# A change to a kernel

A Trainium2 kernel in raw Bass. Each change is traced through the code before it is run; then its result is given, and at the end why.

## The inputs

From the reference program:

~~~python
D_MODEL = 1024
BATCH = 1
SEQ = 256
DEPTH = 1
N_HEADS = 8
QK_NOPE_DIM = 64
QK_ROPE_DIM = 32
V_HEAD_DIM = 64
Q_LORA_RANK = 256
KV_LORA_RANK = 128
ATTN_WIDTH = N_HEADS * V_HEAD_DIM
CONV_WIDTH = 512
CONV_K = 3
N_BRANCH = 2
BRANCH_WIDTH = 512
D_FF = 2816
N_SUB = 3
ROPE_THETA = 10000.0
Q_BLOCK = 128
EPS = 1e-6
IN_COLS = Q_LORA_RANK + KV_LORA_RANK + QK_ROPE_DIM + 3 * CONV_WIDTH + N_BRANCH * D_MODEL
GRID_W = 64
HEAD_DIM_A = 128
N_Q_HEADS_A = 8
N_KV_HEADS_A = 2
HEAD_DIM_B = 64
N_HEADS_PER_DIL = 4
DIL_PAIRS = ((128, 1), (512, 4), (2048, 16))
N_HEADS_B = N_HEADS_PER_DIL * len(DIL_PAIRS)
BAND_BLOCK = 64
N_REL_BUCKETS = 32
REL_MAX_DIST = 1024
D_FF_2 = 4 * D_MODEL
D_PLE = 256
NORM_EPS = 1e-6
NEG_INF = -1e30
SPLIT_SIZES = (
    N_Q_HEADS_A * HEAD_DIM_A,
    N_KV_HEADS_A * HEAD_DIM_A,
    N_KV_HEADS_A * HEAD_DIM_A,
    N_HEADS_B * HEAD_DIM_B,
    N_HEADS_B * HEAD_DIM_B,
    N_HEADS_B * HEAD_DIM_B,
    D_MODEL,
    D_MODEL,
)
def setup_inputs(seed=0):
    out = dict(first_inputs(seed))
    for name, value in second_inputs(seed + 1).items():
        if name != "x":
            out[name + "_2"] = value
    return out
def setup_inputs(seed=0):
    import zlib
    import numpy as np
    out = dict(_drawn_inputs(seed))
    spreads = {}
    factors = {'b_ada': 2.871,
     'q_a_norm': 8.0,
     'kv_a_norm': 8.0,
     'q_norm_nope': 8.0,
     'k_norm_nope': 8.0,
     'q_norm_rope': 8.0,
     'k_norm_rope': 8.0,
     'norm_mix_g_2': 7.644,
     'b_gate_2': 21.684,
     'q_norm_g_2': 8.0,
     'k_norm_g_2': 8.0,
     'norm_ple_g_2': 200.0,
     'norm_mlp_g_2': 5.835,
     'p_2': 3.428,
     'w_ple_gate_2': 4.888,
     'w_ple_2': 3.437}
    for name, (base, spread) in spreads.items():
        noise = np.random.default_rng([zlib.crc32(name.encode()), seed]).standard_normal(out[name].shape)
        drawn = base * np.exp(spread * noise) if base else spread * noise
        out[name] = __import__('jax').numpy.asarray(drawn.astype(out[name].dtype))
    for name, factor in factors.items():
        out[name] = (out[name] * factor).astype(out[name].dtype)
    return out
~~~

## The kernel

This version passes the check below. Parts that the changes do not touch are left out, as marked.

~~~python
from contextlib import ExitStack
import numpy as np
import concourse.bass as bass
from concourse import mybir
from concourse.alu_op_type import AluOpType as ALU
F32, F32R, I32, BF16 = mybir.dt.float32, mybir.dt.float32r, mybir.dt.int32, mybir.dt.bfloat16
FN = mybir.ActivationFunctionType
AXIS = mybir.AxisListType
NR, NS = 4, 4
U = 2048
D, T, NF, NH1 = 1024, 256, 8, 22
EPS = 1e-6
# ... lines 13 to 101 left out
    out, at = {}, 0
# ... lines 103 to 110 left out
def perm(ap):
    return ap.rearrange("p (n a) -> p a n", a=4)
# ... lines 113 to 120 left out
    def then_inc(self, signal, n):
        if self.ins is not None:
            self.ins.then_inc(signal.sem, n)
# ... lines 124 to 126 left out
    def wait_ge(self, signal, value):
        if self.passed.get(signal.name, 0) < value:
            self.passed[signal.name] = value
            if self.e is not None:
                self.e.wait_ge(signal.sem, value)
# ... lines 132 to 151 left out
    def dma_start(self, o, i):
        return Issued(self.e and self.e.dma_start(o, i))
class Turn:
    def __init__(self, ap, before):
        self.ap, self.before = ap, before
# ... lines 157 to 176 left out
class Memory:
    def __init__(self, nc, ctx, wts, xt, c_in, pos, cols_in, rows_in, cons_in, cons2_in, relb, pT, scratch, out):
# ... lines 179 to 181 left out
        self.relb, self.pT, self.scratch, self.out = relb, pT, scratch, out
# ... lines 183 to 196 left out
        self.rows = sb("rows", [128, 64])
# ... lines 198 to 204 left out
        self.nst = sb("nst", [128, 3, 2])
        self.finw = sb("finw", [128, 8])
        self.rc = sb("rc", [128, 3, 2])
        self.wqk = sb("wqk", [128, 2])
        self.nf = sb("nf", [128, 2, 4])
        self.nqf = sb("nqf", [128, 2, 8])
        self.kf = sb("kf", [128, 2, 2])
        self.smx = sb("smx", [128, 4, 8])
        self.rt = sb("rt", [128, 4, 2, 32])
        self.posi = sb("posi", [128, 2], I32)
        self.posf = sb("posf", [128, 2])
        self.zb = Ring([Buf(sb(f"zb{i}", [128, 2])[:, :]) for i in range(6)])
        self.tmp = Ring([Buf(sb(f"tmp{i}", [128, 512])[:, :]) for i in range(6)])
        self.tq = Ring([Buf(sb(f"tq{i}", [128, T])[:, :]) for i in range(4)])
        self.banks = [Buf(ctx.enter_context(nc.psum_tensor(f"bank{i}", [128, 512], F32))[:, :]) for i in range(8)]
        self.ident, self.ones = self.kc("ident"), self.kc("ones")
        self.units = unit_list()
        self.widths = [sum(b - a for _, _, a, b in blocks) for _, blocks in self.units]
        self.offs = [128 * sum(self.widths[:i]) for i in range(len(self.units))]
        self.wunits = [i for i, (kind, _) in enumerate(self.units) if kind == "w"]
        self.windex = {i: w for w, i in enumerate(self.wunits)}
        self.semas, self.events = {}, {}
    def sema(self, name):
        if name not in self.semas:
            self.semas[name] = Signal(name, self.ctx.enter_context(self.nc.semaphore(name)))
        return self.semas[name]
    def kc(self, name):
        a, b = OK[name]
        return self.con[:, a:b]
    def cc(self, name, i=0, n=1):
        a = OC[name][0] + i
        return self.cols[:, a:a + n]
    def reg(self, kb, n, dt=None):
        assert kb * 256 + n <= RK * 256
        key = (kb, n, dt)
        if key not in self.regs:
            name = f"R{kb}_{n}" + ("" if dt is None else "r")
            self.regs[key] = self.nc.alloc_sbuf_tensor_at(name, [128, n], dt or F32, offset=self.R0 + kb * 1024)
        return self.regs[key][:, :]
    def pair(self, kb):
        a = self.reg(kb, 2 * T, F32R)
        return a[:, 0:T], a[:, T:2 * T]
    def hk(self, k):
        return self.h[:, 0, k, 0:T], self.h[:, 1, k, 0:T]
    def hk2(self, k):
        return self.h[:, 0, k, :], self.h[:, 1, k, :]
    def half(self, w, p):
        n = self.widths[self.wunits[w]]
        return n * p // 2, n * (p + 1) // 2
    def qnat(self, t):
        return self.reg(28 + 3 * t, 768).rearrange("p (h d) -> p h d", h=8)
    def knat(self, t):
        return self.reg(36 + 3 * t, 768).rearrange("p (h d) -> p h d", h=8)
    def qrs(self):
        return self.reg(56, 512)
    def v1(self, t):
        return self.reg(24 + 2 * t, 512)
    def gates1(self, f):
        return self.reg(42 + 2 * f, 512)
    def kTA(self):
        return self.reg(24, 512).rearrange("p (h n) -> p h n", h=2)
    def qTA(self):
        return self.reg(16, 2048).rearrange("p (h n) -> p h n", h=8)
    def vA(self, t):
        return self.reg(26 + t, 256)
    def KB(self):
        return self.reg(28, 1536).rearrange("p (a n) -> p a n", a=6)
    def QB(self):
        return self.reg(34, 1536).rearrange("p (a n) -> p a n", a=6)
    def vB(self, t):
        return self.reg(40 + 3 * t, 768)
    def axial(self, i):
# ... lines 277 to 284 stand in the diff
    def p_pair(self):
        return self.reg(34, 512, F32R), self.reg(36, 512, F32R)
def by_head(ap):
    return ap.rearrange("p (h d) -> p h d", h=8)
class Program:
    def __init__(self, m, plan, e):
        self.m, self.plan, self.e = m, plan, Engine(e)
        self.own = None
    def up(self, name, *events, by=1):
        s = self.m.sema(name)
        s.n += by
        for ev in events:
            self.m.events[ev] = (name, s.n)
        self.own = s, s.n
        return s, by
    def at(self, *event):
        if event not in self.m.events:
            assert self.e.e is None, event
            return self.m.sema("early"), 0
        name, n = self.m.events[event]
        return self.m.sema(name), n
    def last(self):
        return self.own
    def turn(self, *turns):
        for t in turns:
            for event in t.before:
                self.e.wait_ge(*self.at(*event))
class Plan:
    def __init__(self, m):
        self.m, self.steps = m, []
        self.loads, self.taken, self.w, self.cur, self.used, self.lead = 0, 0, 0, None, 0, 0
        self.pend, self.split, self.hold = [], set(), False
        self.tiles, self.side, self.every, self.later = 0, None, 4, []
        self.first_ffn()
        self.mixer_1()
        self.second_ffn()
        self.mixer_2()
        self.mlp()
        self.ple()
        assert self.w == len(m.wunits) and self.taken == len(m.units)
    def add(self, name, *args):
        self.steps.append((name, args))
    def load(self):
        if self.loads < len(self.m.units):
            self.add("load", self.loads)
            self.loads += 1
    def take_unit(self):
        i = self.taken
        self.taken += 1
        kind, blocks = self.m.units[i]
        if kind == "ada":
            self.pend += [("ada", i, b, n) for b, (_, n, _, _) in enumerate(blocks)]
        else:
            w = self.m.windex[i]
            self.add("hi", i, w)
            self.pend += [("lo", i, w, p) for p in range(2)]
    def fill(self, n=1):
        for _ in range(0 if self.hold else n):
            self.piece()
    def piece(self):
        if self.pend:
            name, i, *a = self.pend.pop(0)
            self.add(name, i, *a)
            if name == "lo":
                self.split.add(tuple(a))
            if not self.pend or self.pend[0][1] != i:
                self.load()
    def flush(self):
        while self.pend:
            self.piece()
    def need(self, n):
        m = self.m
# ... lines 357 to 372 left out
        before = self.tiles
# ... lines 374 to 777 left out
                self.add("bias_table", b)
                done(b, ("bias_table",))
                self.add("bias_store")
        self.add("gcol", 2, 0.5)
        for f, bank in self.down("f2", bk, NH1, "down"):
            self.residual("f2", f, bank, "m2", True)
    def mixer_2(self):
        m = self.m
        B, tmp, tq = m.banks, m.tmp, m.tq
        bk = Ring(B[0:4])
        norm, made = [], []
        def group(name, n):
            b = [bk.take() for _ in range(2)]
            for k in range(8):
                self.mm(n, "natural", name, k, n, b)
                if not norm and k == 3:
                    norm.append(self.x_norm("m2"))
                    self.add("norm_factors")
            return b
        def turned(name, turns, *args):
            b = B[6].take()
            self.add("turn_2", name, b, *args)
            done(turns, ("turn_2", name))
            self.add("turned_2", name, b, *args)
            done(b, ("turned_2", name))
            made.append(name)
        b = group("kA", 512)
        for t in range(2):
            s = tmp.take()
            self.add("kA_square", t, b[t], s)
            self.add("vA_out", t, b[t])
            self.add("kA_sums", t, s)
            done(s, ("kA_sums", t))
        self.add("kA_rsqrt")
        for t in range(2):
            kn = tmp.take()
            self.add("kA_normed", t, b[t], kn)
            done(b[t], ("kA_normed", t))
            ro, ab = tmp.take(), (tmp.take(), tmp.take())
            self.add("kA_rope", t, kn, ro, ab)
            done(kn, ("kA_rope_in", t))
            done(ab[0], ("kA_rope", t))
            done(ab[1], ("kA_rope", t))
            self.in_tiles(TURN_K[0] + TURN_K[1] * t, lambda t=t, ro=ro: turned(("kA", t), ro, ro))
        for g in range(2):
            b = group(("qA", g), 512)
            for t in range(2):
                s, ro = tmp.take(), tmp.take()
                self.add("qA_square", g, t, b[t], s)
                ab = tmp.take(), tmp.take()
                self.add("qA_rope", g, t, b[t], ro, ab)
                done(b[t], ("qA_rope_in", g, t))
                done(ab[0], ("qA_rope", g, t))
                done(ab[1], ("qA_rope", g, t))
                self.add("qA_sums", g, t, s)
                done(s, ("qA_sums", g, t))
                self.in_tiles(TURN_Q[0] + TURN_Q[1] * t,
                              lambda t=t, g=g, ro=ro: turned(("qA", g, t), ro, ro))
            self.add("qA_rsqrt", g)
        p_b, pt_b = {}, {}
        def normalise(name):
            return lambda n: self.add(name, n, p_b[n])
        def turn4(name):
            def turn(n):
                b, p, pt = B[6].take(), p_b.pop(n), tmp.take()
                self.add("turn_p" + name, n, b, p)
                done(p, ("turn_p" + name, n))
                self.add("turned_p" + name, n, b, pt)
                done(b, ("turned_p" + name, n))
                pt_b[n] = pt
            return turn
        def attention_a():
            while len(made) < 6:
                yield
            def scores(h):
                b, s, p = B[4 + h % 2].take(), tmp.take(), tmp.take()
                self.add("scores_A", h, b)
                self.add("scaled_A", h, b, s)
                done(b, ("scaled_A", h))
                self.add("exp_A", h, s, p)
                done(s, ("exp_A", h))
                p_b[h] = p
            def pv(h):
                o, pt = B[7].take(), pt_b.pop(h)
                self.add("pv_A", h, o, pt)
                done(pt, ("pv_A", h))
                self.add("o_hi_A", h, o)
# ... lines 865 to 870 stand in the diff
        for n, what in ((512, "kB0"), (512, "kqB"), (512, "qB0"), (512, "v0"), (256, "v1")):
            b = group(what, n)
            for t in range(2):
                if what in ("v0", "v1"):
                    self.add("vB_out", what, t, b[t])
                    done(b[t], ("vB_out", what, t))
                    continue
                s = tmp.take()
                self.add("B_out", what, t, b[t], s)
                done(b[t], ("B_out", what, t))
                self.in_tiles(TURN_B[0] + TURN_B[1] * t, lambda t=t, what=what, s=s: turned((what, t), s, s))
        self.finish_side()
        self.add("load_bias", 0)
        def attention_b():
            def scores(n):
                if n % 2 == 0:
                    s_b.update({n: B[4].take(), n + 1: B[5].take()})
                    self.add("scores_B", n // 2, s_b[n], s_b[n + 1])
                b, s, p = s_b.pop(n), tmp.take(), tmp.take()
                self.add("biased_B", n, b, s)
                done(b, ("biased_B", n))
# ... lines 892 to 899 stand in the diff
                if s == 0:
                    o_bank[0] = B[7].take()
                if s % 2:
                    pts = [pt_b.pop(n - 1), pt_b.pop(n)]
                    self.add("pv_B", n // 2, o_bank[0], pts)
                    for pt in pts:
                        done(pt, ("pv_B", n // 2))
                if s == 3:
                    self.add("o_hi_B", t, o_bank[0])
                    self.add("o_lo_B", t, o_bank[0])
                    done(o_bank[0], ("o_B", t))
            yield from in_steps(scores, normalise("normal_B"), turn4("B"), pv)
        self.side, self.every = attention_b(), STEP_B
        def gate(bank, f):
            q = tq.take()
            self.add("gate2_in", f, bank, q)
            self.add("gate2_tanh", f, q)
            self.fill()
            return q
        for f in range(8):
            bank = bk.take()
            for k in range(8):
                self.mm(128, "gate_a", f, k, bank)
            for k in range(8):
                self.mm(128, "out_a", f, k, bank)
            q = gate(bank, f)
            self.add("gated_a", f, bank, q)
            done(q, ("gated_a", f))
            done(bank, ("gated_a", f))
        self.finish_side()
        for f in range(8):
            bank = bk.take()
            for k in range(8):
                self.mm(128, "gate_b", f, k, bank)
            for k in range(2):
                self.mm(128, "out_b", f, k, bank)
            q = gate(bank, 8 + f)
            p = tq.take()
            self.add("gated_b", f, bank, q, p)
            done(q, ("gated_b", f))
            done(bank, ("gated_b", f))
            self.add("sum_2", f, p)
            self.add("sum_hi_2", f, p)
            self.fill()
            self.add("sum_lo_2", f, p)
            done(p, ("sum_lo_2", f))
        for f, bank in self.down("m2", bk, 8, "down_2"):
            self.add("residual_2", f, bank)
            done(bank, ("x", "m2", f))
            self.hold = f >= 6
            self.hx("ml", f)
            self.square("ml", f)
            self.hold = False
    def mlp(self):
        m = self.m
        bk, tmp, tq = Ring(m.banks[0:7]), m.tmp, m.tq
        self.add("load_p")
        for half in range(2):
            for f in range(0, 16, 2):
                bank = bk.take()
                for k in range(8):
                    for i in range(2):
                        self.mm(128, "up_3", half, f, k, i, bank)
                a, q = tmp.take(), tmp.take()
                self.add("relu", half, f, bank, a)
                done(bank, ("relu", half, f))
                self.fill()
                self.add("relu_square", half, f, a, q)
                done(a, ("relu_square", half, f))
                self.add("hid2_hi", half, f, q)
                self.fill()
# ... lines 971 to 1035 left out
            if f == 3:
                bk = Ring(B[0:3])
                turned[1][1] = B[3].take()
        turn(6)
        self.token_factor("fi")
        turn(7)
        for i in range(2):
            self.add("final", i, turned)
            self.add("store", i)
        self.add("end")
def in_steps(*stages):
    for n in range(11):
        yield
        for i in (1, 0, 2, 3):
            if 0 <= n - i < 8:
                stages[i](n - i)
class Sync(Program):
    def run(self):
        steps = {"load_c": self.load_c, "load_con": self.load_con, "load_x": self.load_x, "load": self.load,
                 "load_rows": self.load_rows, "load_mask": self.load_mask, "load_tables": self.load_tables,
                 "bias_store": self.bias_store, "load_bias": self.load_bias, "load_p": self.load_p,
                 "store": self.store, "end": self.end}
        for name, args in self.plan.steps:
            if name in steps:
                steps[name](*args)
    def load_c(self):
        m, e = self.m, self.e
        e.dma_start(m.reg(52, 1024)[0:1, :], m.c_in[0:1, :]).then_inc(*self.up("c_in", ("c",), by=16))
    def load_con(self):
        m, e = self.m, self.e
        e.dma_start(m.con[:, :], m.cons_in[:, :]).then_inc(*self.up("con_in", ("con",), by=16))
    def load_x(self):
        m, e = self.m, self.e
        e.dma_start(m.x[:, 0:4, :], m.xt[:, 0:4, :]).then_inc(*self.up("x0_in", ("x_in", 0), by=16))
        e.dma_start(m.x[:, 4:8, :], m.xt[:, 4:8, :]).then_inc(*self.up("x1_in", ("x_in", 1), by=16))
        e.dma_start(m.cols[:, :], m.cols_in[:, :]).then_inc(*self.up("cols_in", ("cols",), by=16))
    def load(self, i):
        m, e = self.m, self.e
        if i >= NR:
            kind, blocks = m.units[i - NR]
            if kind == "ada":
                e.wait_ge(*self.at("ada", blocks[-1][1]))
            else:
                e.wait_ge(*self.at("lo", m.windex[i - NR], 1))
        w = m.widths[i]
        src = m.wts[m.offs[i]:m.offs[i] + 128 * w].rearrange("(p w) -> p w", p=128)
        e.dma_start(m.raw[:, i % NR, 0:w], src).then_inc(*self.up(f"unit{i % NR}_in", ("unit", i), by=16))
    def load_rows(self):
        m, e = self.m, self.e
        e.dma_start(m.rows[:, :], m.rows_in[0:1, 0:64].to_broadcast([128, 64])).then_inc(
            *self.up("rows_in", ("rows",), by=16))
        e.dma_start(m.posi[:, :], m.pos[:, :]).then_inc(*self.up("pos_in", ("pos",), by=16))
    def load_mask(self):
        m, e = self.m, self.e
        e.wait_ge(*self.at("x", "f1", 7))
        e.dma_start(m.reg(34, 256), m.cons2_in[:, 0:256]).then_inc(*self.up("mask_in", ("mask",), by=16))
    def load_tables(self):
        m, e = self.m, self.e
        e.wait_ge(*self.at("merged_lo", 7))
        e.dma_start(m.reg(45, 256), m.cons2_in[:, OK2["axc"][0]:OK2["axc"][1]]).then_inc(
            *self.up("cosines_in", ("cosines",), by=16))
        e.dma_start(m.reg(44, 256), m.cons2_in[:, OK2["axs"][0]:OK2["axs"][1]]).then_inc(
            *self.up("sines_in", ("sines",), by=16))
        e.dma_start(m.reg(53, 256), m.rows_in[0:1, 64:320].to_broadcast([128, 256])).then_inc(
            *self.up("gains_in", ("gains",), by=16))
        e.dma_start(m.reg(46, 1024), m.cons2_in[:, OK2["onehot"][0]:OK2["band"][1]]).then_inc(
            *self.up("onehot_in", ("onehot",), by=16))
        e.dma_start(m.reg(50, 128), m.relb[:, :]).then_inc(*self.up("rel_in", ("rel",), by=16))
    def bias_store(self):
        m, e = self.m, self.e
        dst = m.scratch[:, :].rearrange("h (m w) -> h m w", m=64)[:, :, 0:512]
# ... lines 1107 to 1124 stand in the diff
        e.dma_start(m.reg(32, 512), m.pT[:, :]).then_inc(*self.up("p_in", ("p",), by=16))
    def store(self, i):
        m, e = self.m, self.e
        e.wait_ge(*self.at("final_low", i))
        e.wait_ge(*self.at("final_high", i))
        e.dma_start(m.out[i, :, :], m.reg(8 + 4 * i, 1024)).then_inc(*self.up(f"out{i}_out", ("out", i), by=16))
    def end(self):
        e = self.e
        e.wait_ge(*self.at("out", 0))
        e.wait_ge(*self.at("out", 1))
        e.wait_ge(*self.at("scratch"))
class Tensor(Program):
    def run(self):
        steps = {"spread_c": self.spread_c, "token_sums": self.token_sums, "spread": self.spread, "up": self.up_tile,
                 "up2": self.up2, "down": self.down, "down_1": self.down_1, "down_2": self.down_2,
                 "down_3": self.down_3, "project": self.project, "c_sums": self.c_sums, "queries": self.queries,
                 "keys": self.keys, "turn_heads": self.turn_heads, "scores_1": self.scores_1, "turn_1": self.turn_1,
                 "pv_1": self.pv_1, "branch": self.branch, "bias_table": self.bias_table, "natural": self.natural,
                 "turn_2": self.turn_2, "scores_A": self.scores_a, "turn_pA": self.turn_pa, "pv_A": self.pv_a,
                 "scores_B": self.scores_b, "turn_pB": self.turn_pb, "pv_B": self.pv_b, "gate_a": self.gate_a,
                 "out_a": self.out_a, "gate_b": self.gate_b, "out_b": self.out_b, "up_3": self.up_3,
                 "embed": self.embed, "embed_gate": self.embed_gate, "turn_out": self.turn_out}
        self.w, self.cur, self.used = 0, None, 0
        for name, args in self.plan.steps:
            if name in steps:
                steps[name](*args)
    def weights(self, n):
        m, e = self.m, self.e
        if self.cur is None:
            self.cur, self.used = self.w, 0
        s, a = self.cur % NS, self.used
        width = m.widths[m.wunits[self.cur]]
        for part in range(a * 2 // width, -(-(a + n) * 2 // width)):
            e.wait_ge(*self.at("lo", self.cur, part))
        return m.ring[:, s, 0, a:a + n], m.ring[:, s, 1, a:a + n]
    def went(self, ins, n, *events):
        self.used += n
        if self.used == self.m.widths[self.m.wunits[self.cur]]:
            events += (("used", self.cur),)
            self.cur, self.w = None, self.w + 1
        if events:
            ins.then_inc(*self.up("products", *events))
    def product(self, o, w, x, start, stop):
        e = self.e
        e.matmul(o, w[0], x[0], start, False)
        e.matmul(o, w[0], x[1], False, False)
        return e.matmul(o, w[1], x[0], False, stop)
    def tile(self, o, x, start, stop, *events):
        w = self.weights(128)
        self.went(self.product(o, w, x, start, stop), 128, *events)
    def spread_c(self, i, bank):
        m, e = self.m, self.e
        e.wait_ge(*self.at("c"))
        e.wait_ge(*self.at("con"))
        c = m.reg(52, 1024)[0:1, 512 * i:512 * i + 512]
        e.matmul(bank.ap, m.ones[0:1, :], c, True, True).then_inc(*self.up("c_spread", ("spread_c", i)))
    def token_sums(self, st, bank, sq):
        m, e = self.m, self.e
        self.turn(bank)
        b = bank.ap
        e.wait_ge(*self.at("acc", st, NF - 2))
        for i in range(2):
            e.matmul(b[:, 256 + 2 * i:258 + 2 * i], m.acc[:, 128 * i:128 * (i + 1)], m.ones[:, 0:2], i == 0, False)
        e.wait_ge(*self.at("square", st, 7))
        e.matmul(b[:, 256:258], sq.ap[:, 0:128], m.ones[:, 0:2], False, True)
        e.matmul(b[:, 258:260], sq.ap[:, 128:256], m.ones[:, 0:2], False, True).then_inc(
            *self.up("token_sums", ("sums", st)))
    def spread(self, st, i, bank, g):
        m, e = self.m, self.e
        e.wait_ge(*self.at("diagonal", st, i))
        e.matmul(bank.ap[:, 128 * i:128 * (i + 1)], m.ones, g.ap[:, 0:128], i == 0, True).then_inc(
# ... lines 1196 to 1353 left out
    def turn_2(self, name, b, src):
# ... lines 1355 to 1358 left out
        elif name[0] == "qA":
            e.wait_ge(*self.at("qA_rope", *name[1:]))
# ... lines 1361 to 1365 left out
    def scores_a(self, h, b):
# ... lines 1367 to 1373 left out
        e.matmul(b.ap[:, 256:512], m.qTA()[:, h, 128:256], k, True, True).then_inc(
            *self.up("scoresA_ready", ("scores_A", h)))
# ... lines 1376 to 1382 left out
    def pv_a(self, h, o, pt):
# ... lines 1384 to 1387 left out
        g = slice(128 * (h // 4), 128 * (h // 4) + 128)
# ... lines 1389 to 1391 left out
    def scores_b(self, n, *banks):
# ... lines 1393 to 1398 left out
        for g in range(3):
            i = 2 * g + a
            for side, b in enumerate(banks):
                rows = slice(64 * side, 64 * side + 64)
                k = m.KB()[rows, i, :] if g == 0 else m.KB()[rows, i, 128 * t:128 * t + 128]
                o = b.ap[:, 0:256] if g == 0 else b.ap[:, 128 + 128 * g:256 + 128 * g]
                ins = e.matmul(o, m.QB()[rows, i, 128 * t:128 * t + 128], k, g == 0, True)
# ... lines 1406 to 1433 left out
    def out_a(self, f, k, bank):
        e = self.e
        e.wait_ge(*self.at("o_A", k))
# ... lines 1437 to 1481 left out
def hx_tiles(m, st, f, permuted):
    src, (hi, lo) = m.x[:, f, :], m.hk(f)
    return (perm(src), classes(hi), classes(lo)) if permuted else (src, hi, lo)
B_PARTS = {"kB0": [("k", 0, 4)], "kqB": [("k", 4, 2), ("q", 4, 2)], "qB0": [("q", 0, 4)]}
class Scalar(Program):
# ... lines 1487 to 1523 left out
    def square(self, st, f, b, permuted):
# ... lines 1525 to 1531 left out
        if permuted:
            o, x = classes(o), perm(x)
# ... lines 1534 to 1539 left out
    def h_hi(self, k):
# ... lines 1541 to 1543 left out
        e.activation(m.hk(k)[0], m.reg(44 + k, 256), FN.Identity, bias=m.mod[:, k:k + 1]).then_inc(
# ... lines 1545 to 1577 left out
    def c_square(self, i, q, zb, sq):
# ... lines 1579 to 1582 left out
        e.activation(sq.ap[:, T * (i % 2):T * (i % 2) + T], q.ap, FN.Square, bias=zb.ap[:, 0:1]).then_inc(
# ... lines 1584 to 1606 left out
    def conv_xs(self, i, xs, zx):
        e = self.e
        e.wait_ge(*self.at("conv_x", i))
        e.activation(xs.ap, xs.ap, FN.Identity, bias=zx.ap[:, 0:1]).then_inc(*self.up("conv_xs", ("conv_xs", i)))
# ... lines 1611 to 1624 left out
    def gate_tanh(self, f, i, q, zb):
# ... lines 1626 to 1632 left out
        e.activation(m.gates1(f)[:, T * i:T * i + T], q.ap, FN.Tanh, scale=0.5, bias=zb.ap[:, 1:2]).then_inc(
# ... lines 1634 to 1670 left out
    def exp_1(self, h, s, p):
# ... lines 1672 to 1674 left out
        for i, (a, b) in enumerate(((0, 256), (256, 384))):
            e.activation(p.ap[:, a:b], s.ap[:, a:b], FN.Exp, scale=-1.0, bias=m[:, i:i + 1],
# ... lines 1677 to 1696 left out
    def gate_silu(self, st, j, s, zb):
# ... lines 1698 to 1700 left out
        e.activation(s.ap, s.ap, FN.Silu, bias=zb.ap[:, 0:1]).then_inc(*self.up("silu", ("gate_silu", st, j)))
# ... lines 1702 to 1715 left out
    def turned_2(self, name, b, src):
        m, e = self.m, self.e
        t = name[-1]
        c = slice(128 * t, 128 * t + 128)
        if name[0] == "kA":
            dst = [m.kTA()[:, :, c]]
        elif name[0] == "qA":
            dst = [m.qTA()[:, 4 * name[1]:4 * name[1] + 4, c]]
        else:
            dst = [(m.KB() if kind == "k" else m.QB())[:, p:p + n, c] for kind, p, n in B_PARTS[name[0]]]
        n = (2 if name[0] == "kA" else 4) // len(dst)
        e.wait_ge(*self.at("turn_2", name))
        for i, d in enumerate(dst):
            src = b.ap[:, 128 * n * i:128 * n * (i + 1)].rearrange("p (a n) -> p a n", n=128)
            e.activation(d, src).then_inc(*self.up("heads_out", *([("turned_2", name)] if i == len(dst) - 1 else [])))
    def exp_a(self, h, s, p):
# ... lines 1732 to 1734 left out
        for t in range(2):
            e.activation(p.ap[:, 256 * t:256 * t + 256], s.ap[:, 256 * t:256 * t + 256], FN.Exp, scale=-1.0,
                         bias=m[:, t:t + 1], accum_out=m[:, 2 + t:3 + t]).then_inc(
# ... lines 1738 to 1747 left out
    def b_out(self, what, t, b, s):
# ... lines 1749 to 1751 left out
        at = 0
        for kind, _, n in B_PARTS[what]:
            c = slice(at, at + 128 * n)
# ... lines 1755 to 1763 left out
    def exp_b(self, n, s, p):
        e, m = self.e, self.m.smx[:, n % 4, :]
        self.turn(p)
        e.wait_ge(*self.at("biased_B", n))
        e.activation(p.ap, s.ap, FN.Exp, scale=-1.0, bias=m[:, 2:3], accum_out=m[:, 4:5]).then_inc(
# ... lines 1769 to 1774 left out
    def o_hi_b(self, t, o):
        m, e = self.m, self.e
        c = slice(128 * t, 128 * t + 128)
# ... lines 1778 to 1780 left out
    def gate2_tanh(self, f, q):
# ... lines 1782 to 1784 left out
        e.activation(q.ap, q.ap, FN.Tanh, scale=0.5, bias=m.bhalf[:, f:f + 1]).then_inc(
# ... lines 1786 to 1795 left out
    def hid2_hi(self, half, f, q):
        e = self.e
        dst = self.m.reg(2 * f, 1024, F32R).rearrange("p (t s n) -> p t s n", t=2, s=2)
        e.wait_ge(*self.at("relu_square", half, f))
        e.activation(dst[:, :, 0, :], q.ap.rearrange("p (t n) -> p t n", t=2)).then_inc(
# ... lines 1801 to 1826 left out
class Elementwise(Program):
# ... lines 1828 to 1834 left out
    def rope(self, o, x, C, S, n, half, w, a, b, read, ready):
# ... lines 1836 to 1841 left out
        def rows(ap):
            return ap.rearrange("p (n k) -> p n k", n=n)
        a, b = a[:, 0:size], b[:, 0:size]
        self.tt(rows(a), rows(x), C.unsqueeze(1).to_broadcast([128, n, w * 2 * half]), ALU.mult)
# ... lines 1846 to 1848 left out
        self.tt(o, rows(a), rows(b), ALU.add, ready)
# ... lines 1850 to 1856 left out
class Vector(Elementwise):
    steps_done = "vector_own"
    def run(self):
        steps = {"ada": self.ada, "lo": self.lo, "sum_squares_0": self.sum_squares_0, "sum_squares": self.sum_squares,
# ... lines 1861 to 1873 left out
                 "qA_rope": self.qa_rope, "qA_sums": self.qa_sums, "qA_rsqrt": self.qa_rsqrt,
                 "scaled_A": self.scaled_a, "normal_A": self.normal_a, "o_lo_A": self.o_lo_a,
                 "biased_B": self.biased_b, "normal_B": self.normal_b, "o_lo_B": self.o_lo_b,
# ... lines 1877 to 1999 left out
    def rope_table(self, b):
# ... lines 2001 to 2004 left out
        e.wait_ge(*self.at("rows"))
# ... lines 2006 to 2010 left out
        for q in range(2):
            w = m.rows[:, 32 * q:32 * q + 32]
# ... lines 2013 to 2130 left out
    def head_factors(self):
        m, e = self.m, self.e
        v, z = m.st_v, m.st_z
        parts = [(slice(24 * t + a, 24 * t + b), n + t) for t in range(2) for a, b, n in ((0, 16, 0), (16, 24, 2))]
# ... lines 2135 to 2262 left out
        e.wait_ge(*self.last())
        self.ts(v, v, m.rc[:, 2, t:t + 1], ALU.mult, EPS, ALU.add)
    def ka_rsqrt(self):
        m, e = self.m, self.e
        e.wait_ge(*self.last())
        self.rsqrt(m.st_v[:, 0:4], m.st_z[:, 0:4], m.st_a[:, 0:4], ("kA_rsqrt",))
    def ka_normed(self, t, b, kn):
        m, e = self.m, self.e
        self.turn(kn)
        e.wait_ge(*self.at("kA_rsqrt"))
        self.ts(m.kf[:, t, :], m.st_z[:, 2 * t:2 * t + 2], m.rc[:, 0, t:t + 1], ALU.mult, 1.0 / Z_SCALE, ALU.mult)
        e.wait_ge(*self.last())
        e.wait_ge(*self.at("vA_out", t))
        e.tensor_tensor(kn.ap[:, 0:256].rearrange("p (h d) -> p h d", h=2),
                        b.ap[:, 0:256].rearrange("p (h d) -> p h d", h=2),
                        m.kf[:, t, :].unsqueeze(2).to_broadcast([128, 2, 128]), ALU.mult).then_inc(
            *self.up("kA_normed", ("kA_normed", t)))
    def ka_rope(self, t, kn, ro, ab):
        m, e = self.m, self.e
        self.turn(ro, *ab)
        e.wait_ge(*self.at("axial"))
        e.wait_ge(*self.at("kA_normed", t))
        c = slice(128 * t, 128 * t + 128)
        self.rope(ro.ap[:, 0:256].rearrange("p (h d) -> p h d", h=2), kn.ap[:, 0:256], m.axial(2)[:, c],
                  m.axial(3)[:, c], 2, 32, 2, ab[0].ap, ab[1].ap, ("kA_rope_in", t), ("kA_rope", t))
    def qa_rope(self, g, t, b, ro, ab):
        m, e = self.m, self.e
        self.turn(ro, *ab)
        e.wait_ge(*self.at("qA_square", g, t))
        c = slice(128 * t, 128 * t + 128)
        self.rope(ro.ap.rearrange("p (h d) -> p h d", h=4), b.ap, m.axial(0)[:, c], m.axial(1)[:, c], 4, 32, 2,
                  ab[0].ap, ab[1].ap, ("qA_rope_in", g, t), ("qA_rope", g, t))
    def qa_sums(self, g, t, s):
        m, e = self.m, self.e
        c = 16 + 8 * g + 4 * t
        e.tensor_reduce(m.st_v[:, c:c + 4], s.ap.rearrange("p (h d) -> p h d", h=4), AXIS.X, ALU.add).then_inc(
            *self.up("head_sums", ("qA_sums", g, t)))
        e.wait_ge(*self.last())
        self.ts(m.st_v[:, c:c + 4], m.st_v[:, c:c + 4], m.rc[:, 2, t:t + 1], ALU.mult, EPS, ALU.add)
    def qa_rsqrt(self, g):
        m, e = self.m, self.e
        c = 16 + 8 * g
        e.wait_ge(*self.last())
        self.rsqrt(m.st_v[:, c:c + 8], m.st_z[:, c:c + 8], m.st_a[:, c:c + 8], ("qA_rsqrt", g))
        e.wait_ge(*self.last())
        for t in range(2):
            self.ts(m.nqf[:, t, 4 * g:4 * g + 4], m.st_z[:, c + 4 * t:c + 4 * t + 4], m.rc[:, 0, t:t + 1], ALU.mult,
                    -SCALE_A / Z_SCALE, ALU.mult, ("nqf", g))
    def scaled_a(self, h, b, s):
        e, m = self.e, self.m.smx[:, h % 4, :]
        self.turn(s)
        e.wait_ge(*self.at("nqf", h // 4))
        e.wait_ge(*self.at("scores_A", h))
        for t in range(2):
            c = slice(256 * t, 256 * t + 256)
            e.tensor_scalar(s.ap[:, c], b.ap[:, c], self.m.nqf[:, t, h:h + 1], None, ALU.mult, ALU.min,
                            accum_out=m[:, t:t + 1]).then_inc(*self.up("masked", *([("scaled_A", h)] if t else [])))
    def normal_a(self, h, p):
        e, m = self.e, self.m.smx[:, h % 4, :]
        e.wait_ge(*self.at("exp_A", h))
        e.reciprocal(m[:, 4:6], m[:, 2:4]).then_inc(*self.up("vector_own"))
        e.wait_ge(*self.last())
        self.ts(p.ap[:, 0:256], p.ap[:, 0:256], m[:, 4:5], ALU.mult)
        e.tensor_scalar(p.ap[:, 256:512], p.ap[:, 256:512], m[:, 5:6], None, ALU.mult).then_inc(
            *self.up("normal", ("normal_A", h)))
    def o_lo_a(self, h, o):
        e = self.e
        hi, lo = self.m.pair(2 * h)
        e.wait_ge(*self.at("o_hi_A", h))
        e.tensor_tensor(lo, o.ap[:, 0:256], hi.bitcast(F32), ALU.subtract).then_inc(*self.up("o_lo", ("o_A", h)))
    def biased_b(self, n, b, s):
# ... lines 2334 to 2348 stand in the diff
                                   ).then_inc(*self.up("masked", *([("biased_B", n)] if g == 2 else [])))
    def normal_b(self, n, p):
        e, m = self.e, self.m.smx[:, n % 4, :]
        e.wait_ge(*self.at("exp_B", n))
        e.reciprocal(m[:, 5:6], m[:, 4:5]).then_inc(*self.up("vector_own"))
        e.wait_ge(*self.last())
        e.tensor_scalar(p.ap, p.ap, m[:, 5:6], None, ALU.mult).then_inc(*self.up("normal", ("normal_B", n)))
    def o_lo_b(self, t, o):
        m, e = self.m, self.e
        c = slice(128 * t, 128 * t + 128)
        e.wait_ge(*self.at("o_hi_B", t))
        e.tensor_tensor(m.OB(1)[:, :, c], o.ap.rearrange("p (a n) -> p a n", a=2)[:, :, c],
                        m.OB(0)[:, :, c].bitcast(F32), ALU.subtract).then_inc(*self.up("o_lo", ("o_B", t)))
    def gate2_in(self, f, bank, q):
        m, e = self.m, self.e
        self.turn(q)
        e.wait_ge(*self.at("rbc", "m2"))
        e.wait_ge(*(self.at("gate_a", f) if f < 8 else self.at("gate_b", f - 8)))
        e.tensor_tensor(q.ap, bank.ap[:, 0:T], m.rbc, ALU.mult).then_inc(*self.up("gate_in", ("gate2_in", f)))
    def gated_a(self, f, bank, q):
        e = self.e
        e.wait_ge(*self.at("scratch"))
        e.wait_ge(*self.at("gate2_tanh", f))
        e.scalar_tensor_tensor(self.m.reg(50 + f, 256), q.ap, 1.0, bank.ap[:, T:2 * T], ALU.add, ALU.mult).then_inc(
            *self.up("gated", ("gated_a", f)))
    def gated_b(self, f, bank, q, p):
        e = self.e
        self.turn(p)
        e.wait_ge(*self.at("gate2_tanh", 8 + f))
        e.scalar_tensor_tensor(p.ap, q.ap, 1.0, bank.ap[:, T:2 * T], ALU.add, ALU.mult).then_inc(
            *self.up("gated", ("gated_b", f)))
    def sum_2(self, f, p):
        e = self.e
        e.wait_ge(*self.at("gated_b", f))
        e.tensor_tensor(p.ap, p.ap, self.m.reg(50 + f, 256), ALU.add).then_inc(*self.up("merged", ("sum_2", f)))
    def sum_lo_2(self, f, p):
        e = self.e
        hi, lo = self.m.pair(2 * f)
        e.wait_ge(*self.at("sum_hi_2", f))
        e.tensor_tensor(lo, p.ap, hi.bitcast(F32), ALU.subtract).then_inc(*self.up("hidden_lo", ("sum_lo_2", f)))
    def residual_2(self, f, bank):
        m, e = self.m, self.e
        x = perm(m.x[:, f, :])
        e.wait_ge(*self.at("down", "m2", f))
        e.scalar_tensor_tensor(x, classes(bank.ap[:, 0:T]), 0.5, x, ALU.mult, ALU.add).then_inc(
            *self.up("x", ("x", "m2", f)))
    def relu_square(self, half, f, a, q):
        e = self.e
        self.turn(q)
        e.wait_ge(*self.at("relu", half, f))
        e.tensor_tensor(q.ap, a.ap, a.ap, ALU.mult).then_inc(*self.up("glu", ("relu_square", half, f)))
    def hid2_lo(self, half, f, q):
        e = self.e
        dst = self.m.reg(2 * f, 1024, F32R).rearrange("p (t s n) -> p t s n", t=2, s=2)
        e.wait_ge(*self.at("hid2_hi", half, f))
        e.tensor_tensor(dst[:, :, 1, :], q.ap.rearrange("p (t n) -> p t n", t=2), dst[:, :, 0, :].bitcast(F32),
                        ALU.subtract).then_inc(*self.up("hidden_lo", ("hid2", half, f)))
    def p_lo(self):
        m, e = self.m, self.e
        hi, lo = m.p_pair()
        e.wait_ge(*self.at("p_hi"))
        e.tensor_tensor(lo, m.reg(32, 512), hi.bitcast(F32), ALU.subtract).then_inc(*self.up("p_lo", ("p_lo",)))
    def down_scaled(self, half, f, bank, q):
        m, e = self.m, self.e
        self.turn(q)
        e.wait_ge(*self.at("rbc", "ml"))
        e.wait_ge(*self.at("down", half, f))
        e.tensor_tensor(q.ap, bank.ap[:, 0:T], m.rbc, ALU.mult).then_inc(
            *self.up("down_scaled", ("down_scaled", half, f)))
    def residual_3(self, half, f, q):
        m, e = self.m, self.e
# ... lines 2420 to 2560 left out
def host_layout(v):
# ... lines 2562 to 2576 left out
    at = 0
    for _, blocks in units:
        n = sum(b - a for _, _, a, b in blocks)
        dst = wts[at:at + 128 * n].reshape(128, n)
        c = 0
        for name, k, a, b in blocks:
            dst[:, c:c + b - a] = m[name][128 * k:128 * (k + 1), a:b]
# ... lines 2584 to 2594 left out
    rows = [v["q_norm_rope"], v["k_norm_rope"], v["q_norm_g_2"], v["k_norm_g_2"]]
# ... lines 2596 to 2600 left out
    return {
        "wts": wts, "xt": feat(v["x"][0]), "c": v["c"], "pos": np.ascontiguousarray(v["positions"].reshape(2, 128).T),
        "cols": np.ascontiguousarray(np.concatenate([cols[n] for n, _ in COLS], 1)),
        "rows": np.ascontiguousarray(np.concatenate([a.reshape(1, -1) for a in rows], 1)),
        "cons": one, "cons2": two, "rel": rel, "pT": feat(v["p_2"][0, 0]).reshape(128, 512),
    }
def kernel(**inputs):
# ... lines 2608 to 2612 left out
    args.append(nc.dram_tensor("scratch", (12, 64 * 768), F32, kind="Internal").ap())
# ... lines 2614 to 2617 left out
~~~

## The check

Each version is built for the chip and then run in the instruction-level simulator with its race detector on. The run must end, and the outputs must be finite and agree with the reference within bounds. A version can fail by a data race, a semaphore race, a deadlock, NaN or inf, wrong values, a read of memory that it has not written, or a refusal by the build. The simulator fills memory that was never written with NaN and refuses most reads of bytes that still belong to an earlier tile.

## Change 1, to the kernel above

~~~diff
--- before.py
+++ after.py
@@ -277,8 +277,10 @@
         return self.reg(54 + i, 256)
     def OB(self, i):
         return self.reg(46 + 2 * i, 512, F32R).rearrange("p (a n) -> p a n", a=2)
-    def bias(self):
-        return self.reg(16, 3072).rearrange("p (h k) -> p h k", h=12)
+    def bias_far(self):
+        return self.reg(16, 3072)[:, 0:8 * 254]
+    def bias_near(self):
+        return self.reg(16, 3072)[:, 8 * 254:8 * 254 + 4 * 258].rearrange("p (h k) -> p h k", h=4)
     def hid2(self, k):
         w = self.reg(2 * (k // 2 * 2), 1024, F32R)[:, 512 * (k % 2):512 * (k % 2) + 512]
         return w[:, 0:T], w[:, T:2 * T]
@@ -865,6 +867,8 @@
                 self.fill()
                 self.add("o_lo_A", h, o)
                 done(o, ("o_A", h))
+                if h == 5:
+                    self.add("load_bias", 1)
             yield from in_steps(scores, normalise("normal_A"), turn4("A"), pv)
         self.norm_rows(norm[0])
         self.side, self.every = attention_a(), STEP_A
@@ -892,8 +896,6 @@
                 self.add("exp_B", n, s, p)
                 done(s, ("exp_B", n))
                 p_b[n] = p
-                if n == 3:
-                    self.add("load_bias", 1)
             o_bank, s_b = [None], {}
             def pv(n):
                 t, s = divmod(n, 4)
@@ -1107,18 +1109,20 @@
         e.wait_ge(*self.at("bias_table"))
         e.dma_start(dst, m.reg(51, 512)[0:12, :].unsqueeze(1).to_broadcast([12, 64, 512])).then_inc(
             *self.up("scratch_out", ("scratch",), by=16))
-    def load_bias(self, t):
-        m, e = self.m, self.e
-        e.wait_ge(*self.at("scratch"))
-        if t == 0:
+    def load_bias(self, far):
+        m, e = self.m, self.e
+        rows = m.scratch[:, 0:64 * 764].rearrange("h (m w) -> m h w", w=764)
+        if far:
+            e.wait_ge(*self.at("scratch"))
+            e.wait_ge(*self.at("scores_A", 7))
+            dst = m.bias_far().rearrange("p (h k) -> p h k", h=8)
+        else:
             e.wait_ge(*self.at("o_A", 7))
-        else:
-            e.wait_ge(*self.at("biased_B", 3))
-        rows = m.scratch[:, 0:64 * 764].rearrange("h (m w) -> m h w", w=764)
+            dst = m.bias_near()
+        h, s, n = (slice(4, 12), 255, 254) if far else (slice(0, 4), 253, 258)
         for i in range(2):
-            s = 255 - 2 * t - i
-            e.dma_start(m.bias()[64 * i:64 * i + 64, :, :], rows[:, :, s:s + 256]).then_inc(
-                *self.up(f"bias{i}_in", ("bias", t, i), by=16))
+            e.dma_start(dst[64 * i:64 * i + 64, :, :], rows[:, h, s - i:s - i + n]).then_inc(
+                *self.up(f"bias{i}_in", ("bias", far, i), by=16))
     def load_p(self):
         m, e = self.m, self.e
         e.wait_ge(*self.at("x", "m2", 7))
@@ -2334,15 +2338,18 @@
         e, m = self.e, self.m.smx[:, n % 4, :]
         t, head = divmod(n, 4)
         self.turn(s)
-        e.wait_ge(*self.at("bias", t, 0))
-        e.wait_ge(*self.at("bias", t, 1))
+        for i in range(2):
+            e.wait_ge(*self.at("bias", 0, i))
         e.wait_ge(*self.at("scores_B", n // 2))
         for g in range(3):
-            w = perm(self.m.bias()[:, 4 * g + head, :])
+            if g == 0:
+                w = perm(self.m.bias_near()[:, head, 2 - 2 * t:258 - 2 * t])
+            else:
+                at = 254 * (4 * (g - 1) + head)
+                w = perm(self.m.reg(16, 3072)[:, at:at + 256])[:, 0:2, :]
             c = slice(0, 256) if g == 0 else slice(128 + 128 * g, 256 + 128 * g)
             na = 4 if g == 0 else 2
             if g:
-                w = w[:, 2 * t:2 * t + 2, :]
                 e.wait_ge(*self.last())
             o_, i_ = (ap[:, c].rearrange("p (a n) -> p a n", a=na) for ap in (s.ap, b.ap))
             e.tensor_tensor_reduce(o_, i_, w, -1.0, m[:, g - 1:g] if g else BIG, ALU.add, ALU.min, m[:, g:g + 1]
~~~

### Trace

1. The diff by hunk.
 - Accessors: `bias()` (12x256 at `reg(16, 3072)`) becomes `bias_far` (columns 0 to 2031) and `bias_near` (columns 2032 to 3063, 4x258).
 - `attention_a`: `load_bias` 1 is added in `pv` when h is 5.
 - `attention_b`: `load_bias` 1 after n = 3 is removed.
 - `Sync.load_bias`: new waits, destinations, source windows; semaphores `bias0_in` and `bias1_in` stay.
 - `biased_b`: waits only for `("bias", 0, i)`; new index arithmetic for w.

2. Accessor bytes. `reg(kb, n)` starts at kb KiB and takes n*4 bytes per partition. Far takes 2032 floats, bytes 0 to 8127 of kb 16. Near takes 4*258 = 1032 floats, ending at column 3064, inside the 3072. The same key (16, 3072, None) is allocated, so no space is added. Overlaps: `qTA` is `reg(16, 2048)`, columns 0 to 2047; `kTA` is kb 24 and 25; `vA` is kb 26 and 27; `KB` starts at 28. Far lies wholly under `qTA`; near lies under the last 16 columns of `qTA`, and `kTA` and `vA`.

3. Plan position. `in_steps` at trip n runs stages in the order 1, 0, 2, 3. `scores(0)` comes at n = 0, `scores(7)` at n = 7, and `pv(5)` at n = 8. So `load_bias` 1 stands after the `scores_A` 7 step and before `finish_side()`, which precedes `self.add("load_bias", 0)`. The Sync order is far, then near.

4. Can far hang Sync? It waits for `scratch` and `scores_A` 7. The scratch store was planned in the second FFN. Everything `scores_A` 7 needs (turned queries, banks, weight loads) stands earlier in the plan, and each engine walks the plan in order. Unit loads queued behind far serve later steps. Near waits for `o_A` 7, which comes from `o_lo_A` 7 before `finish_side` returns, as before. No cycle is visible.

5. Does far overwrite a query still being read? `scores_a` reads `m.qTA()[:, h, 128:256]`, and the event sits on the last product of head 7: `*self.up("scoresA_ready", ("scores_A", h))`. The Trainium skill on TensorE says that matmuls start and complete in program order, so that increment follows the reads of heads 0 to 7. The writers of `qTA` are the `turned_2` copies, which precede the scores. The wait closes it.

6. Does near overwrite keys or values in use? It waits `e.wait_ge(*self.at("o_A", 7))`. `o_lo_a` waits for `o_hi_A` 7, which follows `pv_A` 7. By the same in-order completion, all reads of `vA`, `kTA` and the `qTA` tail are finished. Near and far share no column, so their being in flight together is harmless for memory.

7. Near lost its `scratch` wait. Is the DRAM read unordered? The far branch, earlier in the same Sync program, has `e.wait_ge(*self.at("scratch"))`. The sequencer has passed that wait before near issues, and the wait is for the full 16 of `scratch_out`. Near inherits the order.

8. Source windows. The store writes c = 0 to 511 in each 768-wide row. The 764 view reads m*764 + x, which is row m, c = x - 4m, for m from 0 to 63. Far with i = 0 has x from 255 to 508; with i = 1, 254 to 507; the least c is 254 - 252 = 2 and the greatest 508. Near with i = 0 has x from 253 to 510; with i = 1, 252 to 509; the least c is 0 and the greatest 510. No unwritten gap element is touched.

9. DMA shapes. Far: destination [64, 8, 254], source `rows[:, 4:12, 255 - i:509 - i]`, also [64, 8, 254]. Near: [64, 4, 258] against heads 0 to 3 with a window of 258. They agree, and the inner runs are contiguous.

10. Semaphores. Far raises `bias{i}_in` to 16 and near to 32, so `("bias", 0, i)` is recorded at 32 and `("bias", 1, i)` at 16. `biased_b` waits for event 0 only. Does that leave far uncovered? Far may still be in flight when near issues, and the Trainium skill on DMA warns that two DMAs sharing a semaphore can satisfy an intermediate value early. The printed code waits for no intermediate value: 32 is the sum of both full increments, reached only when both have landed. Both i are waited for, so both partition halves are covered.

11. Near values in `biased_b`. Old: x = 255 - 2t - i + k. New: window start 253 - i plus column 2 - 2t + k gives 255 - 2t - i + k. For t = 0 the slice is 2:258, for t = 1 it is 0:256; each has 256 columns inside 258. `perm` gives [128, 4, 64] as before.

12. Far values. Old: k = 4n + 2t + a with a in 0, 1, so x = 255 - 2t - i + 4n + 2t + a = 255 - i + 4n + a, free of t. New: k = 4n + a from start 255 - i, the same x. Head slot 4(g - 1) + head loads scratch row 4 + that, which is 4g + head. First: g = 1, head 0, offset 0. Middle: g = 2, head 0, offset 1016. Last: g = 2, head 3, offset 1778; the slice nominally reaches 2034, but `[:, 0:2, :]` reads at most 1778 + 253 = 2031. The result is [128, 2, 64], matching `na = 2`.

13. The wait removed with the old second load, `biased_B` 3, guarded an overwrite between t = 0 and t = 1. Neither region is now rewritten between them, so it has nothing left to guard. `at` as a local integer does not hide `self.at`. `e.wait_ge(*self.last())` before g = 1 and 2 stays, keeping the running minimum ordered. Operands remain fp32 in SBUF or PSUM with one PSUM input.

14. Later users of kb 16 to 27: `sum_hi_2` pairs end below kb 16, and `hid2_hi` comes in the MLP after `attention_b` is finished. Nothing printed writes the far bytes between `scores_A` 7 and `biased_B`.

15. Weighing: no fault was found in order, range, index or shape. The riskiest access is the read of far bias under the near event; the cumulative count of 32 on `bias0_in` and `bias1_in` closes it. The forecast is a pass, with a little doubt over how the detector views two DMAs in flight on one semaphore.

Verdict before the run: it passes the check (chance of passing: 82 in 100).

### Result

The version passed the check. It also gave the right result on a Trainium2 chip.

## Why change 1 passed

A near version read memory that it had not written, or went out of bounds:

~~~text
RuntimeError: Attempt to read data for sbuf tensor R50_2048_58 (id: 61) accessed memory that's potentially conflicting with
  - R50_256_135 (line 242, 
~~~

From that version to this one:

~~~diff
--- before.py
+++ after.py
@@ -278,8 +278,8 @@
     def OB(self, i):
         return self.reg(46 + 2 * i, 512, F32R).rearrange("p (a n) -> p a n", a=2)
+    def bias_far(self):
+        return self.reg(16, 3072)[:, 0:8 * 254]
     def bias_near(self):
-        return self.reg(16, 1032).rearrange("p (h k) -> p h k", h=4)
-    def bias_far(self):
-        return self.reg(50, 2048)
+        return self.reg(16, 3072)[:, 8 * 254:8 * 254 + 4 * 258].rearrange("p (h k) -> p h k", h=4)
     def hid2(self, k):
         w = self.reg(2 * (k // 2 * 2), 1024, F32R)[:, 512 * (k % 2):512 * (k % 2) + 512]
@@ -852,5 +852,4 @@
             while len(made) < 6:
                 yield
-            self.add("load_bias", 1)
             def scores(h):
                 b, s, p = B[4 + h % 2].take(), tmp.take(), tmp.take()
@@ -870,5 +869,5 @@
                 done(o, ("o_A", h))
                 if h == 5:
-                    self.add("load_bias", 0)
+                    self.add("load_bias", 1)
             yield from in_steps(scores, normalise("normal_A"), turn4("A"), pv)
         self.norm_rows(norm[0])
@@ -886,4 +885,5 @@
                 self.in_tiles(TURN_B[0] + TURN_B[1] * t, lambda t=t, what=what, s=s: turned((what, t), s, s))
         self.finish_side()
+        self.add("load_bias", 0)
         def attention_b():
             def scores(n):
@@ -1115,10 +1115,8 @@
         if far:
             e.wait_ge(*self.at("scratch"))
-            for g in range(2):
-                for t in range(2):
-                    e.wait_ge(*self.at("qA_rope", g, t))
-            dst = m.bias_far()[:, 0:8 * 254].rearrange("p (h k) -> p h k", h=8)
+            e.wait_ge(*self.at("scores_A", 7))
+            dst = m.bias_far().rearrange("p (h k) -> p h k", h=8)
         else:
-            e.wait_ge(*self.at("scores_A", 7))
+            e.wait_ge(*self.at("o_A", 7))
             dst = m.bias_near()
         h, s, n = (slice(4, 12), 255, 254) if far else (slice(0, 4), 253, 258)
@@ -2349,5 +2347,5 @@
             else:
                 at = 254 * (4 * (g - 1) + head)
-                w = perm(self.m.bias_far()[:, at:at + 256])[:, 0:2, :]
+                w = perm(self.m.reg(16, 3072)[:, at:at + 256])[:, 0:2, :]
             c = slice(0, 256) if g == 0 else slice(128 + 128 * g, 256 + 128 * g)
             na = 4 if g == 0 else 2
~~~

The easiest place to break was where the far bias lies while `attention_b` reads it. That side work is started by `self.side, self.every = attention_b(), STEP_B` and runs through the `gate_a`/`out_a` loop, in which `gated_a` writes `self.m.reg(50 + f, 256)`, kb 50 to 57, until `self.finish_side()`. The near version placed the far bias at `self.reg(50, 2048)`, exactly kb 50 to 57. The message names a read of `R50_2048_58` conflicting with `R50_256_135`. Likely the pair is a `biased_b` read of head slot 0 or 1 (slot 1 starts at column 254 of the 256) after `gated_a` with f = 0; the message is cut before it names the instructions.

Here `bias_far` is `self.reg(16, 3072)[:, 0:8 * 254]`. Neither `gated_a` nor any printed writer inside that loop touches kb 16 to 27. The price is that the load lands on the queries: `e.wait_ge(*self.at("scores_A", 7))` covers that, and near's `o_A` 7 covers keys and values. Both halves raise `bias0_in` and `bias1_in` to 32, and the reader waits for 32. The rule, that a tile's bytes must not be written through another tile during its life, comes from the code's addresses and the message. The passing version ran right on the chip; no chip run of the near one is shown.

The trace in hindsight. Step 14 decided it: it looked for writers of kb 16 to 27 between the load and the `biased_B` reads and found none, which is what the near version's kb 50 to 57 lacked, though it did not name `gated_a`. Recounted: far is 8·254 = 2032 columns; near ends at 3064 of 3072; the last far read is 1778 + 253 = 2031; window indices run from 0 to 510 of the stored 512.

Steps 5 and 6 rested partly on left-out lines, namely the waits in `scores_a`, `pv_a` and `o_hi_a`. The result settles in the simulator step 15's doubt about two DMAs in flight on one semaphore; on the chip it follows from the skill page's account of the increments, since 32 is reached only when both DMAs have added their full 16.

To carry over. When a buffer is moved to a hand-placed address, list every write to those bytes during its whole life, including writes by the main loop that side work is interleaved with, as `gated_a` is here.
